# A change to a kernel

A Trainium2 kernel in raw Bass for eight cores. Each change is traced through the code before it is run; then its result is given, and at the end why.

## The inputs

From the reference program:

~~~python
D_MODEL = 1024
BATCH = 1
SEQ = 1024
DEPTH = 1
CHUNK = 64
EPS = 1e-6
A_WIDTH = 512
CONV_WIDTH_A = 3
N_HEADS = 8
N_KV_HEADS = 2
HEAD_DIM = 64
WINDOW = 128
WINDOW_CHUNKS = WINDOW // CHUNK
SGU_LEN = 128
SGU_GROUPS = 4
SGU_WIDTH = 512
SGU_GROUP_DIM = SGU_WIDTH // SGU_GROUPS
N_BRANCH = 3
BRANCH_WIDTH = 512
D_FF = 2816
CONV_WIDTH_F = 3
SPLIT_SIZES = (A_WIDTH, A_WIDTH, A_WIDTH,
               N_HEADS * HEAD_DIM, N_KV_HEADS * HEAD_DIM, N_KV_HEADS * HEAD_DIM,
               SGU_WIDTH, SGU_WIDTH,
               N_BRANCH * D_MODEL)
D_IN = sum(SPLIT_SIZES)
SPLIT_POINTS = [int(c) for c in np.cumsum(SPLIT_SIZES)[:-1]]
kernel_name = 'hybrid_gated_conv_swa_sgu_convffn'
_drawn_inputs = setup_inputs
def setup_inputs(seed: int = 0) -> dict:
    key = jax.random.key(seed)
    ks = jax.random.split(key, 17)
    f32 = jnp.float32
    nrm = lambda k, shape, scale: jax.random.normal(k, shape, f32) * scale
    return {
        'x': nrm(ks[0], (BATCH, SEQ, D_MODEL), 1.0),
        'mix_norm_g': 1.0 + nrm(ks[1], (DEPTH, D_MODEL), 0.02),
        'w_in': nrm(ks[2], (DEPTH, D_MODEL, D_IN), D_MODEL ** -0.5),
        'b_in': nrm(ks[3], (DEPTH, D_IN), 0.02),
        'conv_a_w': nrm(ks[4], (DEPTH, CONV_WIDTH_A, A_WIDTH), CONV_WIDTH_A ** -0.5),
        'q_norm_g': 1.0 + nrm(ks[5], (DEPTH, HEAD_DIM), 0.02),
        'k_norm_g': 1.0 + nrm(ks[6], (DEPTH, HEAD_DIM), 0.02),
        'attn_sink': nrm(ks[7], (DEPTH, N_HEADS), 0.5),
        'sgu_norm_g': 1.0 + nrm(ks[8], (DEPTH, SGU_WIDTH), 0.02),
        'sgu_w': nrm(ks[9], (DEPTH, SGU_GROUPS, SGU_LEN, SGU_LEN), SGU_LEN ** -0.5),
        'sgu_b': 1.0 + nrm(ks[10], (DEPTH, SGU_GROUPS, SGU_LEN), 0.02),
        'w_branch': nrm(ks[11], (DEPTH, N_BRANCH, BRANCH_WIDTH, D_MODEL), BRANCH_WIDTH ** -0.5),
        'w_out': nrm(ks[12], (DEPTH, D_MODEL, D_MODEL), D_MODEL ** -0.5),
        'ffn_norm_g': 1.0 + nrm(ks[13], (DEPTH, D_MODEL), 0.02),
        'w_up': nrm(ks[14], (DEPTH, D_MODEL, 2 * D_FF), D_MODEL ** -0.5),
        'conv_f_w': nrm(ks[15], (DEPTH, CONV_WIDTH_F, 2 * D_FF), CONV_WIDTH_F ** -0.5),
        'w_down': nrm(ks[16], (DEPTH, D_FF, D_MODEL), D_FF ** -0.5),
    }
def setup_inputs(seed=0):
    import zlib
    import numpy as np
    out = dict(_drawn_inputs(seed))
    spreads = {}
    factors = {'q_norm_g': 8.0,
     'k_norm_g': 8.0,
     'attn_sink': 8.0,
     'sgu_norm_g': 8.0,
     'sgu_b': 8.0,
     'ffn_norm_g': 4.257}
    for name, (base, spread) in spreads.items():
        noise = np.random.default_rng([zlib.crc32(name.encode()), seed]).standard_normal(out[name].shape)
        drawn = base * np.exp(spread * noise) if base else spread * noise
        out[name] = __import__('jax').numpy.asarray(drawn.astype(out[name].dtype))
    for name, factor in factors.items():
        out[name] = (out[name] * factor).astype(out[name].dtype)
    return out
~~~

## The kernel

This version passes the check below. Parts that the changes do not touch are left out, as marked.

~~~python
from contextlib import ExitStack
import concourse.bass as bass
from concourse import mybir
F32 = mybir.dt.float32
F32R = mybir.dt.float32r
ALU = mybir.AluOpType
ACT = mybir.ActivationFunctionType
AX_X = mybir.AxisListType.X
CORES = 8
P = 128
SEQ = 1024
D = 1024
KD = D // P
BR = 512
KB = BR // P
OWN = SEQ // CORES
FRAME = 2 * OWN
HALO = 2
W = HALO + OWN
WA = 2 * HALO + OWN
T2 = FRAME - W
HD = 64
CHUNK = 64
SG = 4
SVV = BR + P
FF_TILES = 22
EPS = 1e-6
TILES = 10
BLOCK = KD * P
RING = 8
SPLIT = 3
EARLY_DOWN = (9, 11, 13)
C_MIX, C_FFN, C_BIAS = 0, 8, 16
N_BIAS = 45
C_CONVF = C_BIAS + N_BIAS
C_CONVA = C_CONVF + 2 * FF_TILES * 3
C_QG = C_CONVA + KB * 3
C_KG, C_SGU, C_SINK, C_MASK = C_QG + 1, C_QG + 2, C_QG + 6, C_QG + 16
C_HEADS = C_QG + 17
C_IDENT = C_HEADS + P
N_CONST = C_IDENT + P
Z_K, Z_Q, Z_U, Z_A, Z_GA, Z_GC, Z_GB, Z_OUT, Z_UP = 0, 1, 5, 9, 21, 37, 53, 69, 77
Z_END = Z_UP + 2 * FF_TILES
BIAS_OF = {Z_K: 0, Z_Q: 1, Z_U: 5, Z_GC: 9, Z_A: 17, Z_GA: 29, Z_GB: 37}
ACT_READS = list(range(Z_U, Z_A)) + list(range(Z_A, Z_GA, 3)) + list(range(Z_GA, Z_OUT, 2))
DVE_READS = [z for z in range(Z_END) if z not in ACT_READS]
DOWN_UNITS = FF_TILES // 2
SVV_UNITS = 3
STREAM = [("kq", i) for i in range(3)] + [("u", i) for i in range(2)] + [("a", i) for i in range(6)]
STREAM += [("svv", i) for i in range(SVV_UNITS)]
for _stage in ("ga", "gc", "gb"):
    STREAM += [(_stage, i) for i in range(KD)]
STREAM += [("out", i) for i in range(KD // 2)]
for _r in range(FF_TILES):
    STREAM += [("up", _r)]
    if _r in EARLY_DOWN:
        STREAM += [("down", EARLY_DOWN.index(_r))]
STREAM += [("down", i) for i in range(SPLIT, DOWN_UNITS)]
POOL_SPLITS = [0] + [SVV_UNITS + i for i in range(SPLIT)]
UNIT = {name: n for n, name in enumerate(STREAM)}
def unit_of(z):
    for z0, stage in ((Z_UP, "up"), (Z_OUT, "out"), (Z_GB, "gb"), (Z_GC, "gc"), (Z_GA, "ga"), (Z_A, "a"), (Z_U, "u"),
                      (Z_K, "kq")):
        if z >= z0:
            return UNIT[stage, (z - z0) // 2], (z - z0) % 2 * BLOCK
LAST_Z = {unit_of(z)[0]: z for z in range(Z_END)}
class Count:
    def __init__(self):
        self.n = 0
    def up(self):
        self.n += 1
        return self.n
def hybrid_layer(nc, x, w_kq, w_svv, w_u, w_gc, w_a, w_ga, w_gb, w_out, w_up, w_down, const, rows, sgu_wt,
                 alibi, out):
    with ExitStack() as ctx:
        def sb(name, shape, dt=F32):
            return ctx.enter_context(nc.sbuf_tensor(name, shape, dt))
        def sem(name):
            return ctx.enter_context(nc.semaphore(name))
        ring = sb("ring", [P, RING, 2 * BLOCK])
        split_hi = sb("split_hi", [P, SPLIT * 2 * BLOCK], F32R)
        split_lo = sb("split_lo", [P, SPLIT * 2 * BLOCK], F32R)
        const_sb = sb("const_sb", [P, N_CONST])
        rows_sb = sb("rows_sb", [P, SVV + SG * W])
        sgu_wt_sb = sb("sgu_wt_sb", [P, SG, P])
        ones = sb("ones", [P, P])
        eps = sb("eps", [P, 1])
        power = sb("power", [P, 1])
        xt = sb("xt", [P, KD, FRAME])
        rms_x = sb("rms_x", [P, FRAME])
        rs_x = sb("rs_x", [P, FRAME])
        h = sb("h", [P, KD, FRAME])
        k_own = sb("k_own", [P, 2, FRAME])
# ... lines 94 to 110 left out
        x1 = sb("x1", [P, KD, W])
# ... lines 112 to 115 left out
        h_hi = parts_hi[:, 0:KD * FRAME].rearrange("p (k t) -> p k t", k=KD)
        h_lo = parts_lo[:, 0:KD * FRAME].rearrange("p (k t) -> p k t", k=KD)
        act_hi = parts_hi[:, :].rearrange("p (k t) -> p k t", k=FF_TILES)
        act_lo = parts_lo[:, :].rearrange("p (k t) -> p k t", k=FF_TILES)
        probs = sb("probs", [P, TILES * P])
        x1_sq = h[:, :, 0:W]
        xg = ring[:, RING - 1, :].rearrange("p (k t) -> p k t", k=KD)
        a_c, a_ch = (t[:, :, :].rearrange("p k t -> p (k t)")[:, 0:KB * WA].rearrange("p (j t) -> p j t", j=KB)
                     for t in (merged, x1))
        scratch = sb("scratch", [P, 4 * FRAME + 4 * 4 * W])
        place = [0]
        def short(n):
            place[0] += n
            assert place[0] <= scratch.shape[1]
            return scratch[:, place[0] - n:place[0]]
        x_sq = short(KD * FRAME).rearrange("p (k t) -> p k t", k=KD)
        place[0] = 0
        k_raw, k_sq, rms_k, rs_k = (short(FRAME) for _ in range(4))
        q_raw, q_sq, rms_q, rs_q = (short(4 * W) for _ in range(4))
# ... lines 135 to 143 left out
        psum = ctx.enter_context(nc.psum_tensor("psum", [P, 8, 512], F32))
        def bank(n, width):
            return psum[:, n, 0:width]
# ... lines 147 to 149 left out
        def col(c):
            return const_sb[:, c:c + 1]
        def bias(z0, i):
            return col(C_BIAS + BIAS_OF[z0] + i)
        ident = const_sb[:, C_IDENT:C_IDENT + P]
        head_ones = const_sb[:, C_HEADS:C_HEADS + P]
        unit_in = [sem(f"unit_in{n}") for n in range(RING)]
        x_in = [sem(f"x_in{n}") for n in range(4)]
        const_in = sem("const_in")
        rows_in = sem("rows_in")
        sgu_wt_in = sem("sgu_wt_in")
        alibi_in = sem("alibi_in")
        k_in = sem("k_in")
        heads_in = sem("heads_in")
        out_done = sem("out_done")
        made = sem("made")
        masked = sem("masked")
        x_squared = sem("x_squared")
        x_gained = sem("x_gained")
        x_added = sem("x_added")
        x_summed = sem("x_summed")
        x_rooted = sem("x_rooted")
        x_scale = sem("x_scale")
        h_ready = sem("h_ready")
        h_split = sem("h_split")
        split_hi_done = sem("split_hi_done")
        split_done = sem("split_done")
        pool_split = sem("pool_split")
        z_done = sem("z_done")
        act_read = sem("act_read")
        dve_read = sem("dve_read")
        qk_biased = sem("qk_biased")
        qk_squared = sem("qk_squared")
        qk_summed = sem("qk_summed")
        qk_rooted = sem("qk_rooted")
        k_ready = sem("k_ready")
        q_ready = sem("q_ready")
        sv_done = sem("sv_done")
# ... lines 188 to 223 left out
        def read_of(z):
            return (act_read, ACT_READS.index(z) + 1) if z in ACT_READS else (dve_read, DVE_READS.index(z) + 1)
        def split_index(n):
            stage, i = STREAM[n]
            return i if stage == "svv" else SVV_UNITS + i
        def loaded(n):
            return unit_in[n % RING], 16 * (n // RING + 1)
        def split_wait(i):
            if i in POOL_SPLITS:
                return pool_split, POOL_SPLITS.index(i) + 1
            return split_done, i + 1 - sum(p < i for p in POOL_SPLITS)
        def freed(n):
            return split_wait(split_index(n)) if STREAM[n][0] in ("svv", "down") else (z_done, LAST_Z[n] + 1)
        def unit_width(n):
            return KD * SVV - 2 * 2 * BLOCK if STREAM[n] == ("svv", 2) else 2 * BLOCK
# ... lines 239 to 241 left out
        block = ctx.enter_context(nc.Block())
        @block.sync
        def _(sp):
            pairs = {"kq": w_kq, "u": w_u, "a": w_a, "out": w_out, "up": w_up, "down": w_down}
            gated = {"gc": w_gc, "ga": w_ga, "gb": w_gb}
            def load(n):
                stage, i = STREAM[n]
                if n >= RING:
                    sp.wait_ge(*freed(n - RING))
                if n == RING - 1:
                    sp.wait_ge(z_done, Z_U)
                    sp.wait_ge(h_ready, KD)
                slot = ring[:, n % RING, :]
                if (stage, i) == ("kq", 2):
                    dst, src = slot[:, 0:BLOCK], w_kq[4]
                elif stage == "svv":
                    dst, src = slot[:, 0:unit_width(n)], w_svv[:, i * 2 * BLOCK:i * 2 * BLOCK + unit_width(n)]
                elif stage in gated:
                    dst, src = slot[:, 0:BLOCK + BR], gated[stage][i]
                else:
                    dst = slot.rearrange("p (b n) -> p b n", b=2)
                    src = pairs[stage][2 * i:2 * i + 2].rearrange("b p n -> p b n")
                sp.dma_start(dst, src).then_inc(unit_in[n % RING], 16)
            def load_x(n):
                sp.dma_start(xt[:, 2 * n:2 * n + 2, :], x[:, 2 * n:2 * n + 2, :]).then_inc(x_in[n], 16)
            load_x(0)
            sp.dma_start(const_sb[:, 0:C_HEADS], const[:, 0:C_HEADS]).then_inc(const_in, 16)
            sp.dma_start(ring[:, 0, 0:BLOCK], w_kq[0]).then_inc(k_in, 16)
            for n in range(1, 4):
                load_x(n)
            sp.dma_start(ring[:, 0, BLOCK:2 * BLOCK], w_kq[1]).then_inc(unit_in[0], 16)
            load(1)
            sp.dma_start(const_sb[:, C_HEADS:N_CONST], const[:, C_HEADS:N_CONST]).then_inc(heads_in, 16)
            for n in range(2, len(STREAM)):
                load(n)
                if STREAM[n] == ("svv", SVV_UNITS - 1):
                    sp.dma_start(rows_sb[:, :], rows.to_broadcast([P, SVV + SG * W])).then_inc(rows_in, 16)
                    sp.dma_start(sgu_wt_sb[:, :, :], sgu_wt).then_inc(sgu_wt_in, 16)
                if STREAM[n] == ("ga", 1):
                    sp.dma_start(probs[:, :], alibi).then_inc(alibi_in, 16)
            for half in range(2):
                cols = slice(half * 512, (half + 1) * 512)
                sp.wait_ge(out_ready, half + 1)
                sp.dma_start(out[:, cols], x1_rows[:, cols]).then_inc(out_done, 16)
            sp.wait_ge(out_done, 32)
        @block.gpsimd
        def _(pool):
            pool.memset(ones[:, :], 1.0).then_inc(made, 1)
            pool.memset(eps[:, :], EPS).then_inc(made, 1)
            pool.memset(power[:, :], -0.5).then_inc(made, 1)
            pool.memset(q_halo[:, :], 0.0).then_inc(made, 1)
            pool.wait_ge(made, 4)
            pool.memset(k_own[HD:P, 0, :], 0.0).then_inc(made, 1)
            pool.wait_ge(made, 5)
            pool.memset(k_own[0:HD, 1, :], 0.0).then_inc(made, 1)
            pool.wait_ge(made, 6)
            def split_unit(n):
                part = split_slot(n)
                pool.wait_ge(split_hi_done, split_index(n) + 1)
                pool.tensor_tensor(split_lo[:, part], ring[:, n % RING, :], split_hi[:, part].bitcast(F32),
                                   ALU.subtract).then_inc(pool_split, 1)
                pool.wait_ge(*split_wait(split_index(n)))
            split_unit(UNIT["svv", 0])
            pool.wait_ge(sgu_wt_in, 16)
            pool.memset(sgu_wt_sb[CHUNK:P, :, 0:CHUNK], 0.0).then_inc(masked, 1)
            pool.wait_ge(masked, 1)
            for grp in range(2):
                pool.wait_ge(sv_squared, grp + 1)
                pool.tensor_scalar(meansq[:, grp:grp + 1], sumsq[:, grp:grp + 1], 1.0 / BR, EPS,
                                   ALU.mult, ALU.add).then_inc(sv_mean, 1)
                pool.wait_ge(sv_mean, grp + 1)
                pool.tensor_tensor(rs_sv[:, grp:grp + 1], meansq[:, grp:grp + 1], power[:, :],
                                   ALU.pow).then_inc(sv_scale, 1)
            pool.wait_ge(sv_biased, 4)
            pool.wait_ge(sv_scale, 2)
            pool.tensor_copy(v_mid[0:HD, :], sv[0:HD, 1, BR:SVV]).then_inc(v_ready, 1)
            pool.wait_ge(v_ready, 1)
            pool.tensor_copy(v_mid[HD:P, :], sv[HD:P, 0, BR:SVV]).then_inc(v_ready, 1)
            pool.wait_ge(v_ready, 2)
            for i in range(1, KD):
                pool.wait_ge(x1_squared, i + 1)
                pool.tensor_tensor(x1_sq[:, 0, :], x1_sq[:, 0, :], x1_sq[:, i, :], ALU.add).then_inc(x1_added, 1)
                pool.wait_ge(x1_added, i)
            for d in range(SPLIT):
                split_unit(UNIT["down", d])
        @block.scalar
        def _(act):
            def split_unit(n):
                stage, i = STREAM[n]
                act.wait_ge(*loaded(n))
                if stage == "down" and i >= SPLIT:
                    act.wait_ge(down_used, i - SPLIT + 1)
                elif stage == "down":
                    act.wait_ge(sv_done, 4)
                act.activation(split_hi[:, split_slot(n)], ring[:, n % RING, 0:unit_width(n)],
                               ACT.Copy).then_inc(split_hi_done, 1)
            def read(z, dst, func, c, width=W):
                act.wait_ge(z_done, z + 1)
                act.activation(dst, bank(z % 4, width), func, bias=col(C_BIAS + c)).then_inc(act_read, 1)
            for n in range(4):
                act.wait_ge(x_in[n], 16)
                act.activation(x_sq[:, 2 * n:2 * n + 2, :], xt[:, 2 * n:2 * n + 2, :], ACT.Square).then_inc(x_squared, 1)
            act.wait_ge(made, 2)
            act.wait_ge(x_summed, 1)
            act.activation(rms_x[:, :], bank(5, FRAME), ACT.Sqrt, bias=eps[:, :], scale=1.0 / D).then_inc(x_rooted, 1)
            act.wait_ge(const_in, 16)
            def add_bias(z, rows_of, squares_of):
                act.wait_ge(*read_of(z))
                act.activation(squares_of, rows_of, ACT.Square, bias=col(C_BIAS + z)).then_inc(qk_squared, 1)
                act.activation(rows_of, rows_of, ACT.Identity, bias=col(C_BIAS + z)).then_inc(qk_biased, 1)
            add_bias(Z_K, k_raw, k_sq)
            act.wait_ge(h_ready, KD)
            act.activation(h_hi, h[:, :, :], ACT.Copy).then_inc(h_split, 1)
            for j in range(4):
                add_bias(Z_Q + j, q_raw[:, j * W:(j + 1) * W], q_sq[:, j * W:(j + 1) * W])
            act.wait_ge(qk_summed, 1)
            act.activation(rms_k, bank(4, FRAME), ACT.Sqrt, bias=eps[:, :], scale=1.0 / HD).then_inc(qk_rooted, 1)
            for g in range(SG):
                read(Z_U + g, u[:, g, :], ACT.Gelu_apprx_tanh, BIAS_OF[Z_U] + g)
            for j in range(KB):
                read(Z_A + 3 * j, a_c[:, j, :], ACT.Identity, BIAS_OF[Z_A] + 3 * j, WA)
                if j == 0:
                    act.wait_ge(qk_summed, 2)
                    act.activation(rms_q.rearrange("p (a b) -> p a b", a=2), psum[:, 6:8, 0:2 * W], ACT.Sqrt,
                                   bias=eps[:, :], scale=1.0 / HD).then_inc(qk_rooted, 1)
                if j == KB - 2:
                    for i in range(SVV_UNITS):
                        split_unit(UNIT["svv", i])
            for grp in range(2):
                rows_v = sv[:, grp, 0:BR]
                act.wait_ge(sv_biased, 2 * grp + 2)
# ... lines 373 to 417 left out
        def _(dve):
            n = Count()
            def stepped(instruction):
                instruction.then_inc(dve_step, 1)
                dve.wait_ge(dve_step, n.up())
            def split_unit(m):
                part = split_slot(m)
                dve.wait_ge(split_hi_done, split_index(m) + 1)
                dve.tensor_tensor(split_lo[:, part], ring[:, m % RING, 0:unit_width(m)], split_hi[:, part].bitcast(F32),
                                  ALU.subtract).then_inc(split_done, 1)
            dve.wait_ge(const_in, 16)
            adds = 0
            for c in range(4):
                dve.wait_ge(x_in[c], 16)
                for k in range(2 * c, 2 * c + 2):
                    dve.tensor_scalar(xg[:, k, :], xt[:, k, :], col(C_MIX + k), None, ALU.mult).then_inc(x_gained, 1)
                dve.wait_ge(x_squared, c + 1)
                for k in range(max(2 * c, 1), 2 * c + 2):
                    if adds:
                        dve.wait_ge(x_added, adds)
                    dve.tensor_tensor(x_sq[:, 0, :], x_sq[:, 0, :], x_sq[:, k, :], ALU.add).then_inc(x_added, 1)
                    adds += 1
            dve.tensor_scalar(q_scale[:, :], col(C_QG), HD ** -0.5, None, ALU.mult).then_inc(dve_step, 1)
            n.up()
            dve.wait_ge(x_rooted, 1)
            dve.reciprocal(rs_x[:, :], rms_x[:, :]).then_inc(x_scale, 1)
            dve.wait_ge(x_scale, 1)
            def scale_product(z, dst, width=W):
                dve.wait_ge(z_done, z + 1)
                dve.tensor_tensor(dst, bank(z % 4, width), rs_x[:, FRAME - width:FRAME], ALU.mult).then_inc(dve_read, 1)
            scale_product(Z_K, k_raw, FRAME)
            scale_product(Z_Q, q_raw[:, 0:W])
            dve.wait_ge(x_gained, KD)
            for k in range(KD):
                dve.tensor_tensor(h[:, k, :], xg[:, k, :], rs_x[:, :], ALU.mult).then_inc(h_ready, 1)
            for j in range(1, 4):
                scale_product(Z_Q + j, q_raw[:, j * W:(j + 1) * W])
            dve.wait_ge(h_split, 1)
            dve.wait_ge(h_ready, KD)
            dve.tensor_tensor(h_lo, h[:, :, :], h_hi.bitcast(F32), ALU.subtract).then_inc(h_split, 1)
            dve.wait_ge(qk_rooted, 1)
            stepped(dve.reciprocal(rs_k, rms_k))
            dve.wait_ge(made, 6)
            dve.wait_ge(qk_biased, 1)
            for g in range(2):
                half = slice(g * HD, (g + 1) * HD)
                dve.scalar_tensor_tensor(out=k_own[half, g, :], in0=k_raw[half, :], scalar=const_sb[half, C_KG:C_KG + 1],
                                         in1=rs_k[half, :], op0=ALU.mult, op1=ALU.mult).then_inc(k_ready, 1)
            def norm_q(j):
                dve.wait_ge(qk_rooted, 2)
                dve.wait_ge(qk_biased, 5)
                every = slice(j * W, (j + 1) * W)
                main, halo = slice(j * W + HALO, (j + 1) * W), slice(j * W, j * W + HALO)
                stepped(dve.reciprocal(rs_q[:, every], rms_q[:, every]))
                dve.scalar_tensor_tensor(out=q_main[:, :, j, :], in0=q_raw[:, main].rearrange("p (c t) -> p c t", t=CHUNK),
                                         scalar=q_scale[:, :], in1=rs_q[:, main].rearrange("p (c t) -> p c t", t=CHUNK),
                                         op0=ALU.mult, op1=ALU.mult).then_inc(q_ready, 1)
                dve.scalar_tensor_tensor(out=q_halo[:, j * HALO:(j + 1) * HALO], in0=q_raw[:, halo], scalar=q_scale[:, :],
                                         in1=rs_q[:, halo], op0=ALU.mult, op1=ALU.mult).then_inc(q_ready, 1)
# ... lines 477 to 482 left out
            def branch_a(j):
                z = Z_A + 3 * j
                dve.wait_ge(*read_of(z))
                dve.wait_ge(z_done, z + 2)
                dve.scalar_tensor_tensor(out=a_ch[:, j, :], in0=bank((z + 1) % 4, WA), scalar=bias(Z_A, 3 * j + 1),
                                         in1=a_c[:, j, :], op0=ALU.add, op1=ALU.mult).then_inc(dve_read, 1)
                dve.wait_ge(*read_of(z + 1))
                stepped(dve.tensor_scalar(a_ch[:, j, 0:2 * HALO], a_ch[:, j, 0:2 * HALO], col(C_MASK), None, ALU.mult))
                taps(y_a[:, j, :], a_ch[:, j, :], W, C_CONVA + 3 * j, dve_step)
                dve.wait_ge(dve_step, n.up())
                dve.wait_ge(z_done, z + 3)
                dve.scalar_tensor_tensor(out=y_a[:, j, :], in0=bank((z + 2) % 4, W), scalar=bias(Z_A, 3 * j + 2),
                                         in1=y_a[:, j, :], op0=ALU.add, op1=ALU.mult).then_inc(dve_read, 1)
            for j in range(KB):
                branch_a(j)
                if j in (1, 2):
                    norm_q(j - 1)
                if j == KB - 2:
                    split_unit(UNIT["svv", 1])
                    split_unit(UNIT["svv", 2])
            norm_q(2)
            norm_q(3)
            dve.wait_ge(rows_in, 16)
            for grp in range(2):
                for half in range(2):
                    cols = slice(half * SVV // 2, (half + 1) * SVV // 2)
                    dve.wait_ge(sv_done, 2 * grp + half + 1)
                    dve.tensor_tensor(sv[:, grp, cols], bank(4 + 2 * grp + half, SVV // 2), rows_sb[:, cols],
                                      ALU.add).then_inc(sv_biased, 1)
# ... lines 512 to 587 left out
            for i in range(KD):
                z = Z_OUT + i
                dve.wait_ge(z_done, z + 1)
                dve.tensor_tensor(x1[:, i, :], bank(z % 4, W), xt[:, i, T2:FRAME], ALU.add).then_inc(dve_read, 1)
                dve.wait_ge(*read_of(z))
                dve.tensor_scalar(x1_g[:, i, :], x1[:, i, :], col(C_FFN + i), None, ALU.mult).then_inc(x1_gained, 1)
            dve.wait_ge(x1_rooted, 1)
            stepped(dve.reciprocal(rs_x1[:, :], rms_x1[:, :]))
# ... lines 596 to 619 left out
            for half in range(2):
                cols = slice(half * 512, (half + 1) * 512)
                dve.wait_ge(down_done, half + 1)
                dve.tensor_tensor(x1_rows[:, cols], bank(4 + half, 512), x1_rows[:, cols], ALU.add).then_inc(out_ready, 1)
        @block.tensor
        def _(pe):
            def product(z, moving, width=W, tiles=KD, first=0, ready=None):
                n, at = unit_of(z)
                pe.wait_ge(*((k_in, 16) if z == Z_K else loaded(n)))
                if z >= 4:
                    pe.wait_ge(*read_of(z - 4))
                for k in range(tiles):
                    if ready:
                        pe.wait_ge(*ready(k))
                    mm = pe.matmul(bank(z % 4, width), ring[:, n % RING, at + k * P:at + (k + 1) * P],
                                   moving[:, k, first:first + width], start=k == 0, stop=k == tiles - 1)
                mm.then_inc(z_done, 1)
            def from_h(z, width=W):
                product(z, h, width, first=FRAME - width, ready=lambda k: (h_ready, k + 1))
            def from_xg(z, width=W):
                product(z, xg, width, first=FRAME - width, ready=lambda k: (x_gained, k + 1))
            def sums(dst, of, squares):
                return pe.matmul(dst, of, squares, start=True, stop=True)
            from_xg(Z_K, FRAME)
            pe.wait_ge(made, 1)
            pe.wait_ge(x_added, KD - 1)
            sums(bank(5, FRAME), ones[:, :], x_sq[:, 0, :]).then_inc(x_summed, 1)
            for j in range(4):
                from_xg(Z_Q + j)
            pe.wait_ge(heads_in, 16)
            pe.wait_ge(qk_squared, 1)
            sums(bank(4, FRAME), head_ones, k_sq).then_inc(qk_summed, 1)
            for g in range(SG):
                from_h(Z_U + g)
            pe.wait_ge(qk_squared, 5)
            sums(bank(6, 2 * W), head_ones, q_sq[:, 0:2 * W])
            sums(bank(7, 2 * W), head_ones, q_sq[:, 2 * W:4 * W]).then_inc(qk_summed, 1)
            def conv_products(j):
                from_h(Z_A + 3 * j, WA)
                from_h(Z_A + 3 * j + 1, WA)
                from_h(Z_A + 3 * j + 2)
            for j in range(KB):
                conv_products(j)
            pe.wait_ge(h_split, 2)
            pe.wait_ge(qk_rooted, 2)
            for grp in range(2):
                tokens = slice(grp * OWN, (grp + 1) * OWN)
                for half in range(2):
# ... lines 668 to 689 left out
            def score():
                pe.wait_ge(q_ready, 8)
                pe.wait_ge(k_ready, 2)
                pe.wait_ge(qk_rooted, 2)
                pe.wait_ge(mix_read, 2)
                for c in range(2):
                    window = ((OWN, CHUNK), (CHUNK, CHUNK)) if c == 0 else ((OWN, P),)
                    for g in range(2):
                        for pair in range(2):
                            at = (2 * g + pair) * P
                            for first, width in window:
                                pe.matmul(psum[:, 4 + c, at:at + width],
                                          q_main[:, c, 2 * pair:2 * pair + 2, :].rearrange("p j t -> p (j t)"),
                                          k_own[:, g, first:first + width], start=True, stop=True)
                                at += width
                for g in range(2):
                    mm = pe.matmul(psum[:, 6, g * P:(g + 1) * P], q_halo[:, :], k_own[:, g, 0:P], start=True, stop=True)
                mm.then_inc(scored, 1)
# ... lines 708 to 774 left out
def build(nc, shapes):
    args = [nc.dram_tensor(k, s, F32, kind="ExternalInput").ap() for k, s in shapes]
    out = nc.dram_tensor("out", (OWN, D), F32, kind="ExternalOutput").ap()
    hybrid_layer(nc, *args, out)
def kernel(**inputs):
# ... lines 780 to 786 left out
    half = np.arange(HD)
# ... lines 788 to 795 left out
    def gated(n, rows):
        return np.concatenate([blocks(w_in, gate_cols[n]), blocks(wb[n][rows], every)], axis=2)
# ... lines 798 to 823 left out
    shared = {
        "w_kq": blocks(w_in, np.concatenate([ko + tile, q_cols])),
        "w_svv": w_in[:, svv_cols].reshape(KD, P, SVV).transpose(1, 0, 2).reshape(P, KD * SVV),
        "w_u": blocks(w_in, u_cols),
        "w_gc": gated(2, np.arange(BR)),
        "w_a": blocks(w_in, a_cols),
# ... lines 830 to 835 left out
    rows = np.concatenate([b_in[svv_cols], np.concatenate([sgu_b[:, P - HALO:], sgu_b], axis=1).reshape(-1)])[None, :]
    sgu_wt = a["sgu_w"][0].transpose(2, 0, 1)
    padded = np.concatenate([np.zeros((OWN, D), f), a["x"][0]])
    in_maps = []
    shared = {k: np.ascontiguousarray(v) for k, v in shared.items()}
    rows, sgu_wt = np.ascontiguousarray(rows), np.ascontiguousarray(sgu_wt)
    for core in range(CORES):
        frame = padded[core * OWN:core * OWN + FRAME]
        const = np.concatenate([
            a["mix_norm_g"][0].reshape(KD, P).T, a["ffn_norm_g"][0].reshape(KD, P).T, b_in[bias_cols].reshape(-1, P).T,
            conv_f, conv_a, np.tile(a["q_norm_g"][0], 2)[:, None], np.tile(a["k_norm_g"][0], 2)[:, None],
# ... lines 847 to 849 left out
        if core == 0:
            alibi[np.broadcast_to(key[None] < OWN, alibi.shape)] = -1e30
        in_maps.append({
            "x": np.ascontiguousarray(frame.reshape(FRAME, KD, P).transpose(2, 1, 0)), **shared,
            "const": np.ascontiguousarray(const), "rows": rows, "sgu_wt": sgu_wt,
            "alibi": np.ascontiguousarray(alibi.reshape(P, TILES * P)),
        })
# ... lines 857 to 862 left out
~~~

## The check

Each version is built for the chip and then run in the instruction-level simulator with its race detector on. The run must end, and the outputs must be finite and agree with the reference within bounds. A version can fail by a data race, a semaphore race, a deadlock, NaN or inf, wrong values, a read of memory that it has not written, or a refusal by the build. The simulator fills memory that was never written with NaN and refuses most reads of bytes that still belong to an earlier tile.

## Change 1, to the kernel above

~~~diff
--- before.py
+++ after.py
@@ -18,7 +18,7 @@
 HALO = 2
 W = HALO + OWN
 WA = 2 * HALO + OWN
-T2 = FRAME - W
+TP = FRAME - WA
 HD = 64
 CHUNK = 64
 SG = 4
@@ -39,15 +39,15 @@
 C_HEADS = C_QG + 17
 C_IDENT = C_HEADS + P
 N_CONST = C_IDENT + P
-Z_K, Z_Q, Z_U, Z_A, Z_GA, Z_GC, Z_GB, Z_OUT, Z_UP = 0, 1, 5, 9, 21, 37, 53, 69, 77
+Z_Q, Z_U, Z_K, Z_A, Z_GA, Z_GC, Z_GB, Z_OUT, Z_UP = 0, 4, 8, 9, 21, 37, 53, 69, 77
 Z_END = Z_UP + 2 * FF_TILES
 BIAS_OF = {Z_K: 0, Z_Q: 1, Z_U: 5, Z_GC: 9, Z_A: 17, Z_GA: 29, Z_GB: 37}
 ACT_READS = list(range(Z_U, Z_A)) + list(range(Z_A, Z_GA, 3)) + list(range(Z_GA, Z_OUT, 2))
 DVE_READS = [z for z in range(Z_END) if z not in ACT_READS]
 DOWN_UNITS = FF_TILES // 2
 SVV_UNITS = 3
-STREAM = [("kq", i) for i in range(3)] + [("u", i) for i in range(2)] + [("a", i) for i in range(6)]
-STREAM += [("svv", i) for i in range(SVV_UNITS)]
+STREAM = [("q", 0), ("q", 1), ("u", 0), ("u", 1), ("k", 0), ("a", 0), ("a", 1), ("a", 2)]
+STREAM += [("svv", 0), ("a", 3), ("svv", 1), ("a", 4), ("svv", 2), ("a", 5)]
 for _stage in ("ga", "gc", "gb"):
     STREAM += [(_stage, i) for i in range(KD)]
 STREAM += [("out", i) for i in range(KD // 2)]
@@ -59,8 +59,8 @@
 POOL_SPLITS = [0] + [SVV_UNITS + i for i in range(SPLIT)]
 UNIT = {name: n for n, name in enumerate(STREAM)}
 def unit_of(z):
-    for z0, stage in ((Z_UP, "up"), (Z_OUT, "out"), (Z_GB, "gb"), (Z_GC, "gc"), (Z_GA, "ga"), (Z_A, "a"), (Z_U, "u"),
-                      (Z_K, "kq")):
+    for z0, stage in ((Z_UP, "up"), (Z_OUT, "out"), (Z_GB, "gb"), (Z_GC, "gc"), (Z_GA, "ga"), (Z_A, "a"), (Z_K, "k"),
+                      (Z_U, "u"), (Z_Q, "q")):
         if z >= z0:
             return UNIT[stage, (z - z0) // 2], (z - z0) % 2 * BLOCK
 LAST_Z = {unit_of(z)[0]: z for z in range(Z_END)}
@@ -70,7 +70,7 @@
     def up(self):
         self.n += 1
         return self.n
-def hybrid_layer(nc, x, w_kq, w_svv, w_u, w_gc, w_a, w_ga, w_gb, w_out, w_up, w_down, const, rows, sgu_wt,
+def hybrid_layer(nc, x_own, x_prev, w_kq, w_svv, w_u, w_gc, w_a, w_ga, w_gb, w_out, w_up, w_down, const, rows, sgu_wt,
                  alibi, out):
     with ExitStack() as ctx:
         def sb(name, shape, dt=F32):
@@ -86,7 +86,8 @@
         ones = sb("ones", [P, P])
         eps = sb("eps", [P, 1])
         power = sb("power", [P, 1])
-        xt = sb("xt", [P, KD, FRAME])
+        xo = sb("xo", [P, KD, WA])
+        xp = sb("xp", [P, KD, TP])
         rms_x = sb("rms_x", [P, FRAME])
         rs_x = sb("rs_x", [P, FRAME])
         h = sb("h", [P, KD, FRAME])
@@ -119,7 +120,7 @@
         act_lo = parts_lo[:, :].rearrange("p (k t) -> p k t", k=FF_TILES)
         probs = sb("probs", [P, TILES * P])
         x1_sq = h[:, :, 0:W]
-        xg = ring[:, RING - 1, :].rearrange("p (k t) -> p k t", k=KD)
+        xg = ring[:, RING - 1, 0:KD * WA].rearrange("p (k t) -> p k t", k=KD)
         a_c, a_ch = (t[:, :, :].rearrange("p k t -> p (k t)")[:, 0:KB * WA].rearrange("p (j t) -> p j t", j=KB)
                      for t in (merged, x1))
         scratch = sb("scratch", [P, 4 * FRAME + 4 * 4 * W])
@@ -128,7 +129,8 @@
             place[0] += n
             assert place[0] <= scratch.shape[1]
             return scratch[:, place[0] - n:place[0]]
-        x_sq = short(KD * FRAME).rearrange("p (k t) -> p k t", k=KD)
+        x_sq = short(KD * WA).rearrange("p (k t) -> p k t", k=KD)
+        xp_sq = probs[:, 0:KD * TP].rearrange("p (k t) -> p k t", k=KD)
         place[0] = 0
         k_raw, k_sq, rms_k, rs_k = (short(FRAME) for _ in range(4))
         q_raw, q_sq, rms_q, rs_q = (short(4 * W) for _ in range(4))
@@ -159,7 +161,8 @@
         rows_in = sem("rows_in")
         sgu_wt_in = sem("sgu_wt_in")
         alibi_in = sem("alibi_in")
-        k_in = sem("k_in")
+        first_in = [sem(f"first_in{n}") for n in range(3)]
+        xp_in = sem("xp_in")
         heads_in = sem("heads_in")
         out_done = sem("out_done")
         made = sem("made")
@@ -171,6 +174,7 @@
         x_rooted = sem("x_rooted")
         x_scale = sem("x_scale")
         h_ready = sem("h_ready")
+        hp_ready = sem("hp_ready")
         h_split = sem("h_split")
         split_hi_done = sem("split_hi_done")
         split_done = sem("split_done")
@@ -178,10 +182,13 @@
         z_done = sem("z_done")
         act_read = sem("act_read")
         dve_read = sem("dve_read")
-        qk_biased = sem("qk_biased")
-        qk_squared = sem("qk_squared")
-        qk_summed = sem("qk_summed")
-        qk_rooted = sem("qk_rooted")
+        q_squared = sem("q_squared")
+        q_biased = sem("q_biased")
+        q_summed = sem("q_summed")
+        q_rooted = sem("q_rooted")
+        k_squared = sem("k_squared")
+        k_summed = sem("k_summed")
+        k_rooted = sem("k_rooted")
         k_ready = sem("k_ready")
         q_ready = sem("q_ready")
         sv_done = sem("sv_done")
@@ -242,7 +249,7 @@
         block = ctx.enter_context(nc.Block())
         @block.sync
         def _(sp):
-            pairs = {"kq": w_kq, "u": w_u, "a": w_a, "out": w_out, "up": w_up, "down": w_down}
+            pairs = {"u": w_u, "a": w_a, "out": w_out, "up": w_up, "down": w_down}
             gated = {"gc": w_gc, "ga": w_ga, "gb": w_gb}
             def load(n):
                 stage, i = STREAM[n]
@@ -252,8 +259,8 @@
                     sp.wait_ge(z_done, Z_U)
                     sp.wait_ge(h_ready, KD)
                 slot = ring[:, n % RING, :]
-                if (stage, i) == ("kq", 2):
-                    dst, src = slot[:, 0:BLOCK], w_kq[4]
+                if stage == "k":
+                    dst, src = slot[:, 0:BLOCK], w_kq[0]
                 elif stage == "svv":
                     dst, src = slot[:, 0:unit_width(n)], w_svv[:, i * 2 * BLOCK:i * 2 * BLOCK + unit_width(n)]
                 elif stage in gated:
@@ -263,16 +270,24 @@
                     src = pairs[stage][2 * i:2 * i + 2].rearrange("b p n -> p b n")
                 sp.dma_start(dst, src).then_inc(unit_in[n % RING], 16)
             def load_x(n):
-                sp.dma_start(xt[:, 2 * n:2 * n + 2, :], x[:, 2 * n:2 * n + 2, :]).then_inc(x_in[n], 16)
+                sp.dma_start(xo[:, 2 * n:2 * n + 2, :], x_own[n]).then_inc(x_in[n], 16)
+            def load_q(j, first, past, done):
+                at = j % 2 * BLOCK
+                sp.dma_start(ring[:, j // 2, at + first:at + past], w_kq[1 + j][:, first:past]).then_inc(done, 16)
             load_x(0)
             sp.dma_start(const_sb[:, 0:C_HEADS], const[:, 0:C_HEADS]).then_inc(const_in, 16)
-            sp.dma_start(ring[:, 0, 0:BLOCK], w_kq[0]).then_inc(k_in, 16)
-            for n in range(1, 4):
-                load_x(n)
-            sp.dma_start(ring[:, 0, BLOCK:2 * BLOCK], w_kq[1]).then_inc(unit_in[0], 16)
-            load(1)
+            load_q(0, 0, BLOCK // 2, first_in[0])
+            load_x(1)
+            load_x(2)
+            load_q(0, BLOCK // 2, BLOCK, first_in[1])
+            load_x(3)
+            load_q(1, 0, BLOCK, unit_in[0])
+            load_q(2, 0, BLOCK, first_in[2])
+            load_q(3, 0, BLOCK, unit_in[1])
+            sp.dma_start(xp[:, :, :], x_prev).then_inc(xp_in, 16)
+            load(2)
             sp.dma_start(const_sb[:, C_HEADS:N_CONST], const[:, C_HEADS:N_CONST]).then_inc(heads_in, 16)
-            for n in range(2, len(STREAM)):
+            for n in range(3, len(STREAM)):
                 load(n)
                 if STREAM[n] == ("svv", SVV_UNITS - 1):
                     sp.dma_start(rows_sb[:, :], rows.to_broadcast([P, SVV + SG * W])).then_inc(rows_in, 16)
@@ -301,7 +316,6 @@
                 pool.tensor_tensor(split_lo[:, part], ring[:, n % RING, :], split_hi[:, part].bitcast(F32),
                                    ALU.subtract).then_inc(pool_split, 1)
                 pool.wait_ge(*split_wait(split_index(n)))
-            split_unit(UNIT["svv", 0])
             pool.wait_ge(sgu_wt_in, 16)
             pool.memset(sgu_wt_sb[CHUNK:P, :, 0:CHUNK], 0.0).then_inc(masked, 1)
             pool.wait_ge(masked, 1)
@@ -340,33 +354,42 @@
                 act.activation(dst, bank(z % 4, width), func, bias=col(C_BIAS + c)).then_inc(act_read, 1)
             for n in range(4):
                 act.wait_ge(x_in[n], 16)
-                act.activation(x_sq[:, 2 * n:2 * n + 2, :], xt[:, 2 * n:2 * n + 2, :], ACT.Square).then_inc(x_squared, 1)
+                act.activation(x_sq[:, 2 * n:2 * n + 2, :], xo[:, 2 * n:2 * n + 2, :], ACT.Square).then_inc(x_squared, 1)
             act.wait_ge(made, 2)
             act.wait_ge(x_summed, 1)
-            act.activation(rms_x[:, :], bank(5, FRAME), ACT.Sqrt, bias=eps[:, :], scale=1.0 / D).then_inc(x_rooted, 1)
+            act.activation(rms_x[:, TP:FRAME], bank(5, WA), ACT.Sqrt, bias=eps[:, :], scale=1.0 / D).then_inc(x_rooted, 1)
             act.wait_ge(const_in, 16)
-            def add_bias(z, rows_of, squares_of):
-                act.wait_ge(*read_of(z))
-                act.activation(squares_of, rows_of, ACT.Square, bias=col(C_BIAS + z)).then_inc(qk_squared, 1)
-                act.activation(rows_of, rows_of, ACT.Identity, bias=col(C_BIAS + z)).then_inc(qk_biased, 1)
-            add_bias(Z_K, k_raw, k_sq)
-            act.wait_ge(h_ready, KD)
-            act.activation(h_hi, h[:, :, :], ACT.Copy).then_inc(h_split, 1)
-            for j in range(4):
-                add_bias(Z_Q + j, q_raw[:, j * W:(j + 1) * W], q_sq[:, j * W:(j + 1) * W])
-            act.wait_ge(qk_summed, 1)
-            act.activation(rms_k, bank(4, FRAME), ACT.Sqrt, bias=eps[:, :], scale=1.0 / HD).then_inc(qk_rooted, 1)
+            def bias_q(j):
+                rows_q = q_raw[:, j * W:(j + 1) * W]
+                act.wait_ge(*read_of(Z_Q + j))
+                act.activation(q_sq[:, j * W:(j + 1) * W], rows_q, ACT.Square,
+                               bias=bias(Z_Q, j)).then_inc(q_squared, 1)
+                act.activation(rows_q, rows_q, ACT.Identity, bias=bias(Z_Q, j)).then_inc(q_biased, 1)
+            bias_q(0)
+            act.wait_ge(xp_in, 16)
+            act.activation(xp_sq, xp[:, :, :], ACT.Square).then_inc(x_squared, 1)
+            for j in range(1, 4):
+                bias_q(j)
+            act.wait_ge(q_summed, 1)
+            act.activation(rms_q.rearrange("p (a b) -> p a b", a=2), psum[:, 6:8, 0:2 * W], ACT.Sqrt,
+                           bias=eps[:, :], scale=1.0 / HD).then_inc(q_rooted, 1)
+            act.wait_ge(x_summed, 2)
+            act.activation(rms_x[:, 0:TP], bank(5, TP), ACT.Sqrt, bias=eps[:, :], scale=1.0 / D).then_inc(x_rooted, 1)
             for g in range(SG):
                 read(Z_U + g, u[:, g, :], ACT.Gelu_apprx_tanh, BIAS_OF[Z_U] + g)
+            act.wait_ge(h_ready, KD)
+            act.wait_ge(hp_ready, KD)
+            act.activation(h_hi, h[:, :, :], ACT.Copy).then_inc(h_split, 1)
+            act.wait_ge(z_done, Z_K + 1)
+            act.activation(k_sq, bank(Z_K % 4, FRAME), ACT.Square, bias=bias(Z_K, 0)).then_inc(k_squared, 1)
+            read(Z_K, k_raw, ACT.Identity, BIAS_OF[Z_K], FRAME)
             for j in range(KB):
                 read(Z_A + 3 * j, a_c[:, j, :], ACT.Identity, BIAS_OF[Z_A] + 3 * j, WA)
                 if j == 0:
-                    act.wait_ge(qk_summed, 2)
-                    act.activation(rms_q.rearrange("p (a b) -> p a b", a=2), psum[:, 6:8, 0:2 * W], ACT.Sqrt,
-                                   bias=eps[:, :], scale=1.0 / HD).then_inc(qk_rooted, 1)
-                if j == KB - 2:
-                    for i in range(SVV_UNITS):
-                        split_unit(UNIT["svv", i])
+                    act.wait_ge(k_summed, 1)
+                    act.activation(rms_k, bank(4, FRAME), ACT.Sqrt, bias=eps[:, :], scale=1.0 / HD).then_inc(k_rooted, 1)
+                else:
+                    split_unit(UNIT["svv", j - 1])
             for grp in range(2):
                 rows_v = sv[:, grp, 0:BR]
                 act.wait_ge(sv_biased, 2 * grp + 2)
@@ -426,46 +449,53 @@
                 dve.tensor_tensor(split_lo[:, part], ring[:, m % RING, 0:unit_width(m)], split_hi[:, part].bitcast(F32),
                                   ALU.subtract).then_inc(split_done, 1)
             dve.wait_ge(const_in, 16)
-            adds = 0
             for c in range(4):
                 dve.wait_ge(x_in[c], 16)
                 for k in range(2 * c, 2 * c + 2):
-                    dve.tensor_scalar(xg[:, k, :], xt[:, k, :], col(C_MIX + k), None, ALU.mult).then_inc(x_gained, 1)
+                    dve.tensor_scalar(xg[:, k, :], xo[:, k, :], col(C_MIX + k), None, ALU.mult).then_inc(x_gained, 1)
                 dve.wait_ge(x_squared, c + 1)
                 for k in range(max(2 * c, 1), 2 * c + 2):
-                    if adds:
-                        dve.wait_ge(x_added, adds)
+                    if k > 1:
+                        dve.wait_ge(x_added, k - 1)
                     dve.tensor_tensor(x_sq[:, 0, :], x_sq[:, 0, :], x_sq[:, k, :], ALU.add).then_inc(x_added, 1)
-                    adds += 1
             dve.tensor_scalar(q_scale[:, :], col(C_QG), HD ** -0.5, None, ALU.mult).then_inc(dve_step, 1)
             n.up()
             dve.wait_ge(x_rooted, 1)
-            dve.reciprocal(rs_x[:, :], rms_x[:, :]).then_inc(x_scale, 1)
+            dve.reciprocal(rs_x[:, TP:FRAME], rms_x[:, TP:FRAME]).then_inc(x_scale, 1)
             dve.wait_ge(x_scale, 1)
             def scale_product(z, dst, width=W):
                 dve.wait_ge(z_done, z + 1)
                 dve.tensor_tensor(dst, bank(z % 4, width), rs_x[:, FRAME - width:FRAME], ALU.mult).then_inc(dve_read, 1)
-            scale_product(Z_K, k_raw, FRAME)
             scale_product(Z_Q, q_raw[:, 0:W])
             dve.wait_ge(x_gained, KD)
             for k in range(KD):
-                dve.tensor_tensor(h[:, k, :], xg[:, k, :], rs_x[:, :], ALU.mult).then_inc(h_ready, 1)
+                dve.tensor_tensor(h[:, k, TP:FRAME], xg[:, k, :], rs_x[:, TP:FRAME], ALU.mult).then_inc(h_ready, 1)
             for j in range(1, 4):
                 scale_product(Z_Q + j, q_raw[:, j * W:(j + 1) * W])
-            dve.wait_ge(h_split, 1)
-            dve.wait_ge(h_ready, KD)
-            dve.tensor_tensor(h_lo, h[:, :, :], h_hi.bitcast(F32), ALU.subtract).then_inc(h_split, 1)
-            dve.wait_ge(qk_rooted, 1)
-            stepped(dve.reciprocal(rs_k, rms_k))
-            dve.wait_ge(made, 6)
-            dve.wait_ge(qk_biased, 1)
-            for g in range(2):
-                half = slice(g * HD, (g + 1) * HD)
-                dve.scalar_tensor_tensor(out=k_own[half, g, :], in0=k_raw[half, :], scalar=const_sb[half, C_KG:C_KG + 1],
-                                         in1=rs_k[half, :], op0=ALU.mult, op1=ALU.mult).then_inc(k_ready, 1)
+            dve.wait_ge(x_squared, 5)
+            for k in range(1, KD):
+                if k > 1:
+                    dve.wait_ge(x_added, KD + k - 2)
+                dve.tensor_tensor(xp_sq[:, 0, :], xp_sq[:, 0, :], xp_sq[:, k, :], ALU.add).then_inc(x_added, 1)
+            dve.wait_ge(x_rooted, 2)
+            dve.reciprocal(rs_x[:, 0:TP], rms_x[:, 0:TP]).then_inc(x_scale, 1)
+            dve.wait_ge(x_scale, 2)
+            for k in range(KD):
+                dve.scalar_tensor_tensor(out=h[:, k, 0:TP], in0=xp[:, k, :], scalar=col(C_MIX + k), in1=rs_x[:, 0:TP],
+                                         op0=ALU.mult, op1=ALU.mult).then_inc(hp_ready, 1)
+            def norm_k():
+                dve.wait_ge(k_rooted, 1)
+                stepped(dve.reciprocal(rs_k, rms_k))
+                dve.wait_ge(made, 6)
+                dve.wait_ge(*read_of(Z_K))
+                for g in range(2):
+                    half = slice(g * HD, (g + 1) * HD)
+                    dve.scalar_tensor_tensor(out=k_own[half, g, :], in0=k_raw[half, :],
+                                             scalar=const_sb[half, C_KG:C_KG + 1], in1=rs_k[half, :],
+                                             op0=ALU.mult, op1=ALU.mult).then_inc(k_ready, 1)
             def norm_q(j):
-                dve.wait_ge(qk_rooted, 2)
-                dve.wait_ge(qk_biased, 5)
+                dve.wait_ge(q_rooted, 1)
+                dve.wait_ge(q_biased, 4)
                 every = slice(j * W, (j + 1) * W)
                 main, halo = slice(j * W + HALO, (j + 1) * W), slice(j * W, j * W + HALO)
                 stepped(dve.reciprocal(rs_q[:, every], rms_q[:, every]))
@@ -493,15 +523,19 @@
                 dve.wait_ge(z_done, z + 3)
                 dve.scalar_tensor_tensor(out=y_a[:, j, :], in0=bank((z + 2) % 4, W), scalar=bias(Z_A, 3 * j + 2),
                                          in1=y_a[:, j, :], op0=ALU.add, op1=ALU.mult).then_inc(dve_read, 1)
+            dve.wait_ge(made, 6)
+            for j in range(4):
+                norm_q(j)
+            dve.wait_ge(h_split, 1)
+            dve.wait_ge(h_ready, KD)
+            dve.wait_ge(hp_ready, KD)
+            dve.tensor_tensor(h_lo, h[:, :, :], h_hi.bitcast(F32), ALU.subtract).then_inc(h_split, 1)
             for j in range(KB):
                 branch_a(j)
-                if j in (1, 2):
-                    norm_q(j - 1)
-                if j == KB - 2:
-                    split_unit(UNIT["svv", 1])
-                    split_unit(UNIT["svv", 2])
-            norm_q(2)
-            norm_q(3)
+                if j == 0:
+                    norm_k()
+                else:
+                    split_unit(UNIT["svv", j - 1])
             dve.wait_ge(rows_in, 16)
             for grp in range(2):
                 for half in range(2):
@@ -588,7 +622,7 @@
             for i in range(KD):
                 z = Z_OUT + i
                 dve.wait_ge(z_done, z + 1)
-                dve.tensor_tensor(x1[:, i, :], bank(z % 4, W), xt[:, i, T2:FRAME], ALU.add).then_inc(dve_read, 1)
+                dve.tensor_tensor(x1[:, i, :], bank(z % 4, W), xo[:, i, WA - W:WA], ALU.add).then_inc(dve_read, 1)
                 dve.wait_ge(*read_of(z))
                 dve.tensor_scalar(x1_g[:, i, :], x1[:, i, :], col(C_FFN + i), None, ALU.mult).then_inc(x1_gained, 1)
             dve.wait_ge(x1_rooted, 1)
@@ -625,43 +659,59 @@
         def _(pe):
             def product(z, moving, width=W, tiles=KD, first=0, ready=None):
                 n, at = unit_of(z)
-                pe.wait_ge(*((k_in, 16) if z == Z_K else loaded(n)))
+                if z == Z_Q:
+                    pe.wait_ge(first_in[0], 16)
+                elif z == Z_Q + 2:
+                    pe.wait_ge(first_in[2], 16)
+                else:
+                    pe.wait_ge(*loaded(n))
                 if z >= 4:
                     pe.wait_ge(*read_of(z - 4))
                 for k in range(tiles):
                     if ready:
                         pe.wait_ge(*ready(k))
+                    if z == Z_Q and k == KD // 2:
+                        pe.wait_ge(first_in[1], 16)
                     mm = pe.matmul(bank(z % 4, width), ring[:, n % RING, at + k * P:at + (k + 1) * P],
                                    moving[:, k, first:first + width], start=k == 0, stop=k == tiles - 1)
                 mm.then_inc(z_done, 1)
             def from_h(z, width=W):
                 product(z, h, width, first=FRAME - width, ready=lambda k: (h_ready, k + 1))
             def from_xg(z, width=W):
-                product(z, xg, width, first=FRAME - width, ready=lambda k: (x_gained, k + 1))
+                product(z, xg, width, first=WA - width, ready=lambda k: (x_gained, k + 1))
             def sums(dst, of, squares):
                 return pe.matmul(dst, of, squares, start=True, stop=True)
-            from_xg(Z_K, FRAME)
+            from_xg(Z_Q)
             pe.wait_ge(made, 1)
             pe.wait_ge(x_added, KD - 1)
-            sums(bank(5, FRAME), ones[:, :], x_sq[:, 0, :]).then_inc(x_summed, 1)
-            for j in range(4):
+            sums(bank(5, WA), ones[:, :], x_sq[:, 0, :]).then_inc(x_summed, 1)
+            for j in range(1, 4):
                 from_xg(Z_Q + j)
+            from_h(Z_U)
+            from_h(Z_U + 1)
             pe.wait_ge(heads_in, 16)
-            pe.wait_ge(qk_squared, 1)
-            sums(bank(4, FRAME), head_ones, k_sq).then_inc(qk_summed, 1)
-            for g in range(SG):
-                from_h(Z_U + g)
-            pe.wait_ge(qk_squared, 5)
+            pe.wait_ge(q_squared, 4)
             sums(bank(6, 2 * W), head_ones, q_sq[:, 0:2 * W])
-            sums(bank(7, 2 * W), head_ones, q_sq[:, 2 * W:4 * W]).then_inc(qk_summed, 1)
+            sums(bank(7, 2 * W), head_ones, q_sq[:, 2 * W:4 * W]).then_inc(q_summed, 1)
+            from_h(Z_U + 2)
+            pe.wait_ge(x_rooted, 1)
+            pe.wait_ge(x_added, 2 * (KD - 1))
+            sums(bank(5, TP), ones[:, :], xp_sq[:, 0, :]).then_inc(x_summed, 1)
+            from_h(Z_U + 3)
+            product(Z_K, h, FRAME, ready=lambda k: (hp_ready, k + 1))
             def conv_products(j):
                 from_h(Z_A + 3 * j, WA)
                 from_h(Z_A + 3 * j + 1, WA)
                 from_h(Z_A + 3 * j + 2)
             for j in range(KB):
                 conv_products(j)
+                if j == 0:
+                    pe.wait_ge(k_squared, 1)
+                    sums(bank(4, FRAME), head_ones, k_sq).then_inc(k_summed, 1)
             pe.wait_ge(h_split, 2)
-            pe.wait_ge(qk_rooted, 2)
+            pe.wait_ge(x_rooted, 2)
+            pe.wait_ge(q_rooted, 1)
+            pe.wait_ge(k_rooted, 1)
             for grp in range(2):
                 tokens = slice(grp * OWN, (grp + 1) * OWN)
                 for half in range(2):
@@ -690,7 +740,6 @@
             def score():
                 pe.wait_ge(q_ready, 8)
                 pe.wait_ge(k_ready, 2)
-                pe.wait_ge(qk_rooted, 2)
                 pe.wait_ge(mix_read, 2)
                 for c in range(2):
                     window = ((OWN, CHUNK), (CHUNK, CHUNK)) if c == 0 else ((OWN, P),)
@@ -840,7 +889,8 @@
     shared = {k: np.ascontiguousarray(v) for k, v in shared.items()}
     rows, sgu_wt = np.ascontiguousarray(rows), np.ascontiguousarray(sgu_wt)
     for core in range(CORES):
-        frame = padded[core * OWN:core * OWN + FRAME]
+        frame = padded[core * OWN:core * OWN + FRAME].reshape(FRAME, KD, P).transpose(2, 1, 0)
+        own, prev = np.ascontiguousarray(frame[:, :, TP:]), np.ascontiguousarray(frame[:, :, 0:TP])
         const = np.concatenate([
             a["mix_norm_g"][0].reshape(KD, P).T, a["ffn_norm_g"][0].reshape(KD, P).T, b_in[bias_cols].reshape(-1, P).T,
             conv_f, conv_a, np.tile(a["q_norm_g"][0], 2)[:, None], np.tile(a["k_norm_g"][0], 2)[:, None],
@@ -850,7 +900,7 @@
         if core == 0:
             alibi[np.broadcast_to(key[None] < OWN, alibi.shape)] = -1e30
         in_maps.append({
-            "x": np.ascontiguousarray(frame.reshape(FRAME, KD, P).transpose(2, 1, 0)), **shared,
+            "x_own": np.ascontiguousarray(own.reshape(P, 4, 2 * WA).transpose(1, 0, 2)), "x_prev": prev, **shared,
             "const": np.ascontiguousarray(const), "rows": rows, "sgu_wt": sgu_wt,
             "alibi": np.ascontiguousarray(alibi.reshape(P, TILES * P)),
         })
~~~

### Trace

1. The diff in order:
- Constants: `T2` becomes `TP = 256 - 132 = 124`. The z order becomes Q 0-3, U 4-7, K 8, A 9-20. `STREAM` puts svv 0, 1, 2 at units 8, 10, 12. `unit_of` follows the new order.
- Buffers: `xt` becomes `xo` and `xp`. `xg` and `x_sq` shrink to WA columns, and `xp_sq` lies in `probs`.
- Semaphores: `k_in` becomes `first_in` x3 and `xp_in`. `hp_ready` is new, and the qk semaphores are divided into q and k.
- SP: new first loads, with `load` called from unit 2.
- Pool: `split_unit(UNIT["svv", 0])` is removed.
- ACT: q bias first, then the xp squares and root, U, `h_hi`, K, then the A reads with svv splits at j = 1, 2, 3.
- DVE: own and previous columns are normalised separately, and q norms come before branch a. svv 0, 1, 2 are split at j = 1, 2, 3.
- PE: new product order, with bank 5 used twice and banks 4, 6, 7 for sums.
- Host: `x_own` and `x_prev`.

2. Space. `xt` held 8*256 = 2048 floats; `xo` 1056 plus `xp` 992 is 2048. There is no growth.

3. z bookkeeping. `ACT_READS` starts 4, 5, 6, 7, 8, 9, 12. ACT performs U x4, K, then A, so `read(Z_K, ...)` brings `act_read` to 5, which is `read_of(8)`. `DVE_READS` starts 0, 1, 2, 3, 10, 11, matching DVE's order. `unit_of(8)` gives ("k", 0) and `unit_of(9)` gives ("a", 0). Consistent.

4. First loads. Unit 0's second block and unit 1's second block each raise their `unit_in` to 16. z = 0 waits on `first_in[0]`, then on `first_in[1]` at k = 4; z = 1 waits on `unit_in[0]`; z = 2 waits on `first_in[2]`; z = 3 waits on `unit_in[1]`. Every q block has its own wait. The source `x_own[n]` is [128, 264] and its destination is [128, 2, 132]. The element counts and order agree; the Trainium skill does not say whether the builder wants equal ranks, so this stays a small doubt.

5. Does slot 7 lose `xg` early? `load(7)` waits for `z_done` 4, so all four q products are finished, and for `h_ready` 8, DVE's last read of `xg`. Closed.

6. Scratch overlap. `x_sq` covers 0:1056 and `q_raw` begins at 1024, so they share 32 columns. DVE writes `q_raw` after `x_rooted` 1, which follows `x_summed` 1 and `x_added` 7; every add of `x_sq` had completed. `k_sq` and `k_raw` are written by ACT, which has waited for `x_summed`. Closed.

7. `xp_sq` against the alibi load. The load follows unit 15, whose `freed(7)` requires `z_done` 15. PE's second bank 5 sum precedes z = 7, so the last read is over. DVE's adds were required by `x_added` 14. Closed.

8. Halves of h. U reads columns 126:256, inside the own part 124:256, under `h_ready`. K reads 0:256 waiting on `hp_ready` only, but PE has already waited for `h_ready` 8 at U. ACT's `h_hi` waits for both counts.

9. PSUM. Bank 5 is rewritten after `x_rooted` 1, ACT's read of it. K sits in bank 0 and ACT reads it twice; before z = 12 PE waits for `k_squared` 1 and `act_read` 5, covering both reads. Bank 4 waits for `k_squared`, and the later user of banks 4-7 waits for `x_rooted` 2, `q_rooted` 1 and `k_rooted` 1.

10. Can the root chain cycle? PE reaches the q sums after z = 5, and ACT gives `q_squared` 4 from DVE's first four reads. z = 6 and z = 7 need only DVE reads of z = 2 and 3. The second sum needs `x_added` 14, which DVE reaches through `x_squared` 5. K at z = 8 needs `act_read` 1, which ACT issues after `x_summed` 2. No cycle.

11. Who now raises `pool_split`? The unchanged line is `POOL_SPLITS = [0] + [SVV_UNITS + i for i in range(SPLIT)]`, that is [0, 3, 4, 5]. So `split_wait(0)` is still `(pool_split, 1)`. Pool's call for svv 0 is gone. DVE now splits svv 0, but its helper ends in `.then_inc(split_done, 1)`. `pool_split` therefore stays 0 until Pool's loop over `down`.

12. SP by hand:
- load 8 waits for `z_done` 2, load 10 for 6, load 12 for 9;
- load 13 waits for 11, load 14 for 13, load 15 for 15. All are reachable.
- load 16 is ("ga", 2): `freed(8)`, with `STREAM[8] == ("svv", 0)`, gives `split_wait(0)` = `(pool_split, 1)`.

SP stops there unless Pool increments.

13. Can Pool increment? Its first remaining `split_unit` is `UNIT["down", 0]`. Before that it waits for `x1_squared` up to 8. DVE's `x1` needs z = 69 to 76, whose `out` weights are loaded after the 24 gated units, far past unit 16. The down split also needs `split_hi_done` 4, where ACT waits for the down unit to be loaded. SP waits on Pool, and Pool waits on data that SP has not issued. A cycle, on every schedule.

14. Even past that point, Pool's first down split would raise `pool_split` to 1 and then wait for `split_wait(3)` = `(pool_split, 2)`, which only Pool could satisfy. A second permanent wait.

15. Could a race come earlier? `split_wait(1)` is `(split_done, 1)`, and that count is now met by DVE's split of svv 0; `split_wait(2)` is met by svv 1. SP's reuse of svv 1's slot is load 18, beyond the stop at 16. The PE waits before the sv products are in left-out lines. If they use `split_wait` for unit 0 first, PE also stops at `pool_split` 1; a count one too low for svv 1 or 2 could otherwise surface as a race there. That is possible only, not shown.

16. Weighing. The load reorder, the two halves of x and the bank reuse all close. The stale 0 in `POOL_SPLITS`, with its increment moved to `split_done`, leaves SP at load 16 on every schedule. The off-by-one on `split_done` is second, and the rank of the `x_own` source third. The forecast is a deadlock.

Verdict before the run: it deadlocks (chance of passing: 3 in 100).

### Result

The version deadlocked.

~~~text
DeadlockException: Deadlock detected!
simulate(): machine quiescent with 37 timeline(s) still parked — deadlock:
  core 0 I-1855: parked on SemWait { wait: SyncWait { sync_type: semaphore, id: 135, ant_name: Some("pool_split"), wait_mode: sem_ge_imm, wait_value: Some(1), wait_reg: None }, receive_overhead_ns: 29 }
  core 0 I-229: parked on SemWait { wait: SyncWait { sync_type: semaphore, id: 151, ant_name: Some("sv_squared"), wait_mode: sem_ge_imm, wait_value: Some(1), wait_reg: None }, receive_overhead_ns: 35 }
[cut]
~~~

## Trying a fix

Step 11 found it: the stale 0 in `POOL_SPLITS` makes `split_wait(0)` ask for `pool_split` 1, as parked I-1855 does. I-229, parked on `sv_squared` 1, is downstream on Pool. The list must name only Pool's down splits; the message is cut, hiding the remaining timelines.

~~~diff
--- before.py
+++ after.py
@@ -57,5 +57,5 @@
         STREAM += [("down", EARLY_DOWN.index(_r))]
 STREAM += [("down", i) for i in range(SPLIT, DOWN_UNITS)]
-POOL_SPLITS = [0] + [SVV_UNITS + i for i in range(SPLIT)]
+POOL_SPLITS = [SVV_UNITS + i for i in range(SPLIT)]
 UNIT = {name: n for n, name in enumerate(STREAM)}
 def unit_of(z):
~~~

`split_wait` now gives `split_done` 1, 2, 3 for the svv units, `pool_split` 1, 2, 3 for the first down units, and `split_done` 4 onwards after them. These match the helpers' increments, so load 16 and Pool's own waits can pass. Left-out product lines that name a count by hand, or a race hidden behind the deadlock, remain the risk. No buffer grows, and a pass is likely. Chance of passing: 88 in 100.

The patched version passed the check.

The pass confirms that `split_wait` now asks each semaphore for counts that its engine raises, and that no second fault shows in this check; the patched version was not run on a chip. The patch cures the fault, adds no order beyond the wait for each unit's own split and gives up no part of the change. Calling the `sv_squared` wait "downstream" rested on left-out lines. No other printed place needs mending.

## Why change 1 failed

The deciding rule comes from the code: a wait must name a semaphore and a count that some reachable instruction raises. Before the change, Pool's own `split_unit(UNIT["svv", 0])` met `split_wait(0)`, so the leading 0 in the list was right. A chip would hang as well, since the only increments of `pool_split` left, those of Pool's `down` splits, come behind that wait (not run).

The trace in hindsight. Steps 11 to 13 decided it and hold. Step 13 places Pool's blockage at `x1_squared`; the message shows Pool already parked earlier, at `sv_squared`, so the PE wait that step 15 left open over unseen lines is likely real. The second faults, in step 14 (`pool_split` 2 for the first down split) and step 15 (`split_done` one too low for svv 1 and 2), come from the same list and are gone from the patched version. Its pass also settles step 4's doubt about the rank of `x_own[n]` for the build and the simulator.

To carry over. When a unit of work moves from one engine to another, recompute each table that maps the unit to a semaphore and count, and check that every wait built from it is met by the engine that now does the work.
